# A change to a kernel

A Trainium2 kernel in Tile. Each change is traced through the code before it is run; then its result is given, and at the end why.

## The inputs

From the reference program:

~~~python
D_MODEL = 1024
BATCH = 1
SEQ = 256
DEPTH = 2
CHUNK = 64
EPS = 1e-6
ROPE_BASE = 10000.0
RET_HEADS = 4
RET_DIM = 128
RET_VDIM = 128
ATT_HEADS = 8
ATT_DIM = 64
ATT_LEFT_CHUNKS = 8
REL_CLIP = 128
REL_SIZE = CHUNK - 1 + REL_CLIP + 1
SB_HEADS = 16
SB_DIM = 64
SB_BLOCK = 128
N_EXPERTS = 16
N_GROUPS = 4
TOP_K = 2
D_EXPERT = 512
N_EVEN = (DEPTH + 1) // 2
N_ODD = DEPTH // 2
RET_W = RET_HEADS * RET_DIM
RET_VW = RET_HEADS * RET_VDIM
ATT_W = ATT_HEADS * ATT_DIM
EVEN_IN = 2 * RET_W + 2 * RET_VW + 3 * ATT_W
EVEN_MIX = RET_VW + ATT_W
EVEN_SPLITS = (RET_W, 2 * RET_W, 2 * RET_W + RET_VW, 2 * RET_W + 2 * RET_VW,
               2 * RET_W + 2 * RET_VW + ATT_W, 2 * RET_W + 2 * RET_VW + 2 * ATT_W)
SB_W = SB_HEADS * SB_DIM
ODD_IN = 3 * SB_W
HEAD_DIM = 64
ROPE_DIM = HEAD_DIM // 4
ROPE_THETA = 500000.0
Q_BLOCK = 128
FOX_HEADS = D_MODEL // (2 * HEAD_DIM)
NSA_HEADS = D_MODEL // (2 * HEAD_DIM)
NSA_KV_GROUPS = 2
NSA_HPG = NSA_HEADS // NSA_KV_GROUPS
def setup_inputs(seed=0):
    out = dict(first_inputs(seed))
    for name, value in second_inputs(seed + 1).items():
        if name != "x":
            out[name + "_2"] = value
    return out
def setup_inputs(seed=0):
    import zlib
    import numpy as np
    out = dict(_drawn_inputs(seed))
    spreads = {}
    factors = {'att_q_norm_g': 8.0,
     'att_k_norm_g': 3.837,
     'ev_cmp_pos_k_2': 29.431,
     'ev_cmp_pos_v_2': 4.089,
     'od_lambda_2': 8.0,
     'od_subln_g_2': 64.0,
     'att_rel_bias': 3.241}
    for name, (base, spread) in spreads.items():
        noise = np.random.default_rng([zlib.crc32(name.encode()), seed]).standard_normal(out[name].shape)
        drawn = base * np.exp(spread * noise) if base else spread * noise
        out[name] = __import__('jax').numpy.asarray(drawn.astype(out[name].dtype))
    for name, factor in factors.items():
        out[name] = (out[name] * factor).astype(out[name].dtype)
    return out
~~~

## The kernel

This version passes the check below. Parts that the changes do not touch are left out, as marked.

~~~python
import math
from collections import deque
from contextlib import ExitStack, contextmanager
import numpy as np
import concourse.bass as bass
import concourse.tile as tile
from concourse import mybir
from concourse._compat import with_exitstack
F32 = mybir.dt.float32
F32R = mybir.dt.float32r
BF16 = mybir.dt.bfloat16
I32 = mybir.dt.int32
# ... lines 13 to 17 left out
P = 128
D = 1024
S = 256
# ... lines 21 to 29 left out
FIRST = 2
# ... lines 31 to 56 left out
def shape_constants():
# ... lines 58 to 63 left out
    keep, ko = _pack([
# ... lines 65 to 67 left out
        ("before", np.tile(np.concatenate([np.arange(4)[None, :] > np.arange(4)[:, None],
                                           np.arange(4)[None, :] < np.arange(4)[:, None]], axis=1).reshape(1, 32), (P, 1))),
# ... lines 70 to 72 left out
        ("slots", np.tile(np.arange(1, 257), (P, 1))),
# ... lines 74 to 87 left out
    t = np.arange(S)
# ... lines 89 to 106 left out
    return {"keep": keep, "masks": masks, "sums": sums, "first": first, "hot": np.ascontiguousarray(hot)}, ko, fo
class Net:
    def __init__(self, ctx, tc, I, C, ko, fo):
        self.tc, self.nc, self.I, self.C = tc, tc.nc, I, C
# ... lines 111 to 114 left out
        self.ring = en(tc.tile_pool(name="ring", bufs=RING))
        self.hl = en(tc.tile_pool(name="hl", bufs=HL))
        self.sp = en(tc.tile_pool(name="sp", bufs=2))
        self.htp = en(tc.tile_pool(name="ht", bufs=1))
# ... lines 119 to 124 left out
        self.stream, self.split_units, self.raws, self.live, self.hold = deque(), deque(), {}, 0, False
# ... lines 126 to 132 left out
    def phase(self, name, ring=0, shared=False):
# ... lines 134 to 150 left out
    def bank(self, shape, name="bk", dt=F32):
# ... lines 152 to 156 left out
        elif len(shape) == 4:
# ... lines 158 to 182 left out
        return pool.tile(shape, F32, tag="hTlo" if pool is self.htp else "w", name="w")
# ... lines 184 to 197 left out
    def plan_rows(self, W, ks=None):
# ... lines 199 to 208 left out
    def plan_out(self, W, order=None):
# ... lines 210 to 235 left out
        I = self.I
# ... lines 237 to 419 left out
    def hT_tiles(self):
        return (self.htp.tile([P, KD, S], F32R, tag="hThi", name="hThi"),
                self.htp.tile([P, KD, S], F32R, tag="hTlo", name="hTlo"))
# ... lines 423 to 431 left out
    def norm_cols(self, ps, hT, t, k0, A=None, B=None, both=False):
# ... lines 433 to 440 left out
        if B is None:
            f = self.sp.tile([P, 4, P], F32, tag="e1", name="hTf")
# ... lines 443 to 454 left out
        f = self.sp.tile([P, 4, P], F32, tag="e1", name="hTf")
# ... lines 456 to 503 left out
    def spread(self, ap, rs, scale=1.0):
        ps = self.bank([P, S], name="rsb")
# ... lines 506 to 508 left out
        R = ap.tile([P, S], F32, name="rsb")
# ... lines 510 to 533 left out
    def start(self):
        nc, I = self.nc, self.I
        self.kt = self.gp.tile([P, self.C["keep"].shape[1]], F32, name="kt")
# ... lines 537 to 552 left out
        cc = self.sp.tile([8, P], F32, tag="gt", name="cc")
        o, r, n = self.ko["inv2"]
        self.dma(cc, I["c"].rearrange("o (k p) -> (o k) p", p=P))
        self.dma(self.kt[:, 0:o + n], self.C["keep"][:, 0:o + n])
# ... lines 557 to 559 left out
    def biases(self):
        I = self.I
        v = self.sp.tile([P, P], F32, tag="e2", name="v1")
# ... lines 563 to 570 left out
    def vectors(self, ap):
        nc, I = self.nc, self.I
# ... lines 573 to 576 left out
        self.dma(self.kt[:, o:], self.C["keep"][:, o:])
# ... lines 578 to 598 left out
        mk = self.sp.tile([P, 4 * P], F32, tag="e2", name="mk")
# ... lines 600 to 621 left out
    def ada(self, n, aside=False):
        nc, I = self.nc, self.I
        for l, w, half in [self.ada_todo.popleft() for _ in range(n)]:
# ... lines 625 to 628 left out
            if aside:
                row = self.sp.tile([P, 512], F32, tag="gt", name="adarow")
            else:
                ps = self.bank([P, 512], name="ada")
            for r in range(2):
                raw = self.ada_raw.popleft() if self.ada_raw else self.ada_part(l, w, half, r)
                for j in range(4):
# ... lines 636 to 639 left out
                    elif r + j == 0:
# ... lines 641 to 644 left out
            if not aside:
                row = self.sp.tile([P, 512], F32, tag="gt", name="adarow")
# ... lines 647 to 676 left out
    def out_start(self, oT, W, ks, parts, order=None):
# ... lines 678 to 720 left out
    def add_gated(self, gate):
        nc = self.nc
        def done(t, ps):
            for c in range(2):
                tmp = self.sp.tile([P, 512], F32, tag="gt" if t else "e2", name="gt2")
# ... lines 726 to 730 left out
    def post_norm(self, ps, t, gbc, rs=None, out=None):
# ... lines 732 to 738 left out
        for c in range(2):
            tmp.append(self.sp.tile([P, 512], F32, tag="e2", name="gt2"))
# ... lines 741 to 782 left out
    def p_T(self, ap, p, bufs=2):
# ... lines 784 to 812 left out
    def rel_setup(self, ap):
        nc, I = self.nc, self.I
# ... lines 815 to 822 left out
        rbT = self.sp.tile([96, 2, 8], F32, tag="gt", name="rbT")
# ... lines 824 to 827 left out
        ext = self.sp.tile([8, 384], F32, tag="gt", name="rbE")
# ... lines 829 to 831 left out
    def mixer0(self):
        nc, I = self.nc, self.I
        W = I["even_w_in"][0]
        fo = self.fo
        with self.phase("m0") as ap:
            oT = ap.tile([P, KD, S], F32R, name="oTh"), ap.tile([P, KD, S], F32R, name="oTl")
# ... lines 838 to 874 left out
            def rotated(dst):
                def evac(t, ps):
                    v = ps.rearrange("p (h two d) -> p h two d", h=4, two=2)
                    t1 = self.sp.tile([P, 4, 2, 64], F32, tag="e1", name="e1")
                    t2 = self.sp.tile([P, 4, 2, 64], F32, tag="e2", name="e2")
# ... lines 880 to 893 left out
            def normed(i, g, scale):
                def evac(t, ps):
                    sq = self.sp.tile([P, 512], F32, tag="e1", name="e1")
# ... lines 897 to 902 left out
                    qn = self.sp.tile([P, 8, 64], F32, tag="e2", name="e2")
                    nc.vector.tensor_tensor(qn, ps.rearrange("p (h d) -> p h d", h=8),
                                            r.unsqueeze(2).to_broadcast([P, 8, 64]), op=ALU.mult)
                    if not att:
                        att["qk"] = self.sp.tile([P, 2, 4, S], F32, tag="xn", name="aqk", bufs=1)
# ... lines 908 to 969 left out
            for t in range(2):
                sq = self.sp.tile([P, 512], F32, tag="e1", name="e1")
# ... lines 972 to 975 left out
                g = self.sp.tile([P, 4, 128], F32, tag="e2", name="e2")
# ... lines 977 to 1003 left out
            def out(h):
# ... lines 1005 to 1007 left out
                o = self.bank([P, S], name="ao")
# ... lines 1009 to 1017 left out
    def router(self, l):
# ... lines 1019 to 1021 left out
        rwa = self.sp.tile([P, KD, NE], F32, tag="gt", name="rwa")
        self.rwp = self.sp.tile([P, KD, 2, NE], F32R, tag="e1", name="rwp")
# ... lines 1024 to 1027 left out
        rwb = self.sp.tile([P, KD, NE], F32, tag="gt", name="rwb")
# ... lines 1029 to 1033 left out
    def moe(self, l):
        nc, I, tc = self.nc, self.I, self.tc
# ... lines 1036 to 1038 left out
        with self.phase(f"moe{l}", MOE_RING, True) as mp:
# ... lines 1040 to 1046 left out
            kept = self.sp.tile([P, 4, 256], F32R, tag="gate", name="kept")
# ... lines 1048 to 1054 left out
            def logits(t):
# ... lines 1056 to 1060 left out
                lg[t] = self.sp.tile([2 * NE, P], F32, tag="gt", name="lg")
# ... lines 1062 to 1079 left out
            for t in range(2):
                scored(t)
            self.warm(WARM[2])
            nc.scalar.activation(sc, sc, AF.Sigmoid)
            parts(1)
            sel = mp.tile([P, 2, 16], F32, name="sel")
            V.tensor_tensor(sel, sc, rbias.unsqueeze(1).to_broadcast([P, 2, 16]), op=ALU.add)
            def rank(val, n, nm):
                c = self.sp.tile([P, n, 4, 8], F32, tag="gt", name=nm + "c")
                own = val.unsqueeze(3).to_broadcast([P, n, 4, 4])
                other = val.unsqueeze(2).to_broadcast([P, n, 4, 4])
                V.tensor_tensor(c[:, :, :, 0:4], other, own, op=ALU.is_gt)
                V.tensor_tensor(c[:, :, :, 4:8], other, own, op=ALU.is_ge)
                m = self.k("before").rearrange("p (a b) -> p a b", a=4).unsqueeze(1).to_broadcast([P, n, 4, 8])
                V.tensor_tensor(c, c, m, op=ALU.mult)
                r = mp.tile([P, n, 4], F32, name=nm + "r")
                V.tensor_reduce(r, c, axis=AX.X, op=ALU.add)
                return r
            sel4 = sel.rearrange("p t (g e) -> p (t g) e", e=4)
            pair = mp.tile([P, 8, 6], F32, name="pair")
            V.tensor_tensor(pair[:, :, 0:3], sel4[:, :, 0:3], sel4[:, :, 1:4], op=ALU.add)
            V.tensor_tensor(pair[:, :, 3:5], sel4[:, :, 0:2], sel4[:, :, 2:4], op=ALU.add)
            V.tensor_tensor(pair[:, :, 5:6], sel4[:, :, 0:1], sel4[:, :, 3:4], op=ALU.add)
            gs = mp.tile([P, 2, 4], F32, name="gs")
            V.tensor_reduce(gs.rearrange("p t g -> p (t g)"), pair, axis=AX.X, op=ALU.max)
            re = rank(sel4, 8, "e")
            rg = rank(gs, 2, "g")
            V.tensor_scalar(re, re, 1.5, None, op0=ALU.is_lt)
            pick = mp.tile([P, 2, 16], BF16, name="pick")
            V.scalar_tensor_tensor(pick.rearrange("p t (g e) -> p (t g) e", e=4),
                                   rg.rearrange("p t g -> p (t g)").unsqueeze(2).to_broadcast([P, 8, 4]), 0.5, re,
                                   op0=ALU.is_lt, op1=ALU.mult)
            pr = self.bank([P, 2, 16], name="pr")
            ones = self.b16["ones"]
            mm(pr[:, 0, :], self.b16["lexc"], pick[:, 0, :], start=True, stop=True)
            mm(pr[:, 1, :], ones, pick[:, 0, :], start=True, stop=False)
            mm(pr[:, 1, :], self.b16["lexc"], pick[:, 1, :], start=False, stop=True)
            rk = mp.tile([P, 2, 16], F32, name="rk")
            V.scalar_tensor_tensor(rk, pr, 1.0, pick, op0=ALU.add, op1=ALU.mult)
            pc = self.bank([1, 16], name="pc")
            mm(pc, ones[:, 0:1], pick[:, 0, :], start=True, stop=False)
            mm(pc, ones[:, 0:1], pick[:, 1, :], start=False, stop=True)
            self.warm(WARM[3])
            cnt = mp.tile([1, 8], F32, name="cnt")
            V.tensor_reduce(cnt, pc.rearrange("p (a b) -> p a b", b=2), axis=AX.X, op=ALU.max)
            for p in range(FIRST):
                V.tensor_tensor(cnt[:, 7:8], cnt[:, p:p + 1], cnt[:, 7:8], op=ALU.max)
            cnti = mp.tile([1, 8], I32, name="cnti")
            V.tensor_copy(cnti, cnt)
            cs = mp.tile([P, 2, 16], F32, name="cs")
            V.tensor_tensor(cs, sc, pick, op=ALU.mult)
            den = mp.tile([P, 2], F32, name="den")
            V.tensor_reduce(den, cs, axis=AX.X, op=ALU.add)
            V.reciprocal(den, den)
            V.tensor_tensor(cs, cs, den.unsqueeze(2).to_broadcast([P, 2, 16]), op=ALU.mult)
            ch = mp.tile([P, 2, 16], F32R, name="ch")
            cl = mp.tile([P, 2, 16], F32R, name="cl")
            self.split(cs, ch, cl)
            def hot(ps, c0, n):
                m, ohs = 2 * len(ps), []
                io = slots[:, c0:c0 + n].unsqueeze(1).to_broadcast([P, m, n])
                for t in range(2):
                    if m == 4:
                        oh = kept[:, t, :].rearrange("p (e s) -> p e s", e=m)
                    else:
                        oh = mp.tile([P, m, n], F32R, tag=f"oh{m}{t}", name="oh")
                    e = rk[:, t, 2 * ps[0]:2 * ps[0] + m].unsqueeze(2).to_broadcast([P, m, n])
                    V.tensor_tensor(oh, e, io, op=ALU.is_equal)
                    ohs.append(oh.rearrange("p e s -> p (e s)"))
                return ohs
            def gather(oh, hg, k0=0, k1=KD):
                n = hg.shape[2]
                per = min(512 // n, 4)
                for b0 in range(k0, k1, per):
                    ph = self.bank([P, per, n], name="ph")
                    for b in range(per):
                        for i, (t, xx) in enumerate(((0, xh), (0, xl), (1, xh), (1, xl))):
                            pin(mm(ph[:, b, :], xx[:, t, 128 * (b0 + b):128 * (b0 + b) + 128], oh[t],
                                   start=i == 0, stop=i == 3))
                    for b in range(per):
                        k = b0 + b
                        nc.scalar.activation(hg[:, k, :], ph[:, b, :], AF.Identity,
                                             scale=A[:, k:k + 1], bias=B[:, k:k + 1])
            def places(oh, p, r, keep=True):
                pS = self.bank([P, 256], name="pS")
                pw = self.bank([P, 16], name="pw")
                for t in range(2):
                    self.tr(pS[:, 128 * t:128 * t + 128], oh[t].bitcast(F32))
                    mm(pw, oh[t], ch[:, t, :], start=t == 0, stop=False)
                    mm(pw, oh[t], cl[:, t, :], start=False, stop=t == 1)
                if keep:
                    Sm = kept[:, 3 if r else 2, :]
                    ws = mp.tile([P, 1], F32, tag="ws", name="ws", bufs=3)
                else:
                    Sm = self.sp.tile([P, 256], F32R, tag="e1", name="Sma")
                    ws = mp.tile([P, 1], F32, tag="wsa", name="wsa")
                nc.scalar.copy(Sm, pS)
                m = 32 if r else 64
                for i in range(P // m):
                    e = 2 * p + i % 2
                    nc.scalar.copy(ws[m * i:m * i + m, :], pw[m * i:m * i + m, e:e + 1])
                return Sm, ws
            def up(p, W):
                new = p % 2 == 0
                if new:
                    hg = self.sp.tile([P, KD, 256], F32, tag="xn", name="hg", bufs=1)
                    self.first = hot((p, p + 1), 0, 64), hg
                    gather(*self.first, 0, 4)
                oh, hg = self.first
                q = slice(128 * (p % 2), 128 * (p % 2) + 128)
                pg = self.bank([P, 512], name="pg")
                pu = self.bank([P, 512], name="pu")
                for w, pp in ((W[0], pg), (W[1], pu)):
                    for k in range(KD):
                        if new and w is W[0] and k == 4:
                            gather(oh, hg, 4, 8)
                        for j in range(2):
                            pin(mm(pp[64 * j:64 * j + 64, :], hg[:, k, q][:, 64 * j:64 * j + 64], w[j][k // 4][:, k % 4, :],
                                   start=k == 0, stop=k == KD - 1, tile_position=(0, 64 * j)))
                if self.pending:
                    self.pending()
                Sm, ws = places([oh[t][:, q] for t in range(2)], p, 0)
                hd = self.sp.tile([P, 512], F32, tag="e1", name="hd")
                nc.scalar.activation(hd, pg, AF.Silu)
                V.tensor_tensor(hd, hd, pu, op=ALU.mult)
                pt = self.bank([P, 4, P], name="hT")
                for k in range(4):
                    self.tr(pt[:, k, :], hd[:, 128 * k:128 * k + 128])
                hidT = self.sp.tile([P, 4, P], F32, tag="e2", name="hidT")
                V.tensor_copy(hidT, pt)
                return hidT, Sm, ws
            def scatter(py, t, c, Sm, eh, el):
                mm(py, Sm, eh, start=True, stop=False)
                mm(py, Sm, el, start=False, stop=True)
                xs = self.x[:, t, 512 * c:512 * c + 512]
                V.tensor_tensor(xs, xs, py, op=ALU.add)
            def down(W, hidT, Sm, ws, last=False):
                eo = self.htp.tile([P, 4, 512], F32R, tag="hThi", name="eo")
                po = [self.bank([P, 512], name="po") for c in range(2)]
                for k0 in (0, 2):
                    for c in range(2):
                        for k in range(k0, k0 + 2):
                            for j in range(2):
                                pin(mm(po[c][64 * j:64 * j + 64, :], hidT[:, k, 64 * j:64 * j + 64],
                                       W[2][j][k // 2][:, k % 2, 512 * c:512 * c + 512], start=k == 0, stop=k == 3,
                                       tile_position=(0, 64 * j)))
                eh, el = [eo[:, c, :] for c in range(2)], [eo[:, 2 + c, :] for c in range(2)]
                order = [(c, t) for c in range(2) for t in range(2)]
                def back(n=4):
                    for c, t in [order.pop(0) for i in range(n)]:
                        scatter(self.bank([P, 512], name="py"), t, c, Sm[:, 128 * t:128 * t + 128], eh[c], el[c])
                for c in range(2):
                    cs = slice(512 * c, 512 * c + 512)
                    of = self.sp.tile([P, 512], F32, tag="gt", name="of")
                    V.scalar_tensor_tensor(of, po[c], ws, gate[:, cs], op0=ALU.mult, op1=ALU.mult)
                    if last and c:
                        back(1)
                    nc.scalar.copy(eh[c], of)
                    lo = V.tensor_tensor(el[c], of, eh[c].bitcast(F32), op=ALU.subtract)
                    if last:
                        pin(lo)
                    if last and c == 0:
                        self.table("natural_log_exp_and_others")
                self.pending = back
                if last:
                    back(3)
                    if l:
                        self.split_ahead(PRE)
            def more_up(p, r, W, hidT, keep):
                oh = hot((p,), 32 + 32 * r, 32)
                hg = self.sp.tile([P, KD, 64], F32, tag="e1", name="hga")
                gather(oh, hg)
                pp = self.bank([P, 512], name="pgu")
                for gu in ((0, 1),) if W else ((0,), (1,)):
                    w = W[:2] if W else [weights(src, 512, p, self.spare) if c in gu else None
                                         for c, src in enumerate(("exp_w_gate", "exp_w_up"))]
                    for k in range(KD):
                        for c in gu:
                            for j in range(2):
                                i = 2 * c + j
                                mm(pp[32 * i:32 * i + 32, :], hg[:, k, 32 * j:32 * j + 32], w[c][j][k // 4][:, k % 4, :],
                                   start=k == 0, stop=k == KD - 1, tile_position=(0, 32 * i))
                twice = self.sp.tile([P, 2, 2, 64], F32R, tag="gt", name="ohd")
                for t in range(2):
                    V.tensor_copy(twice[:, t], oh[t].unsqueeze(1).to_broadcast([P, 2, 64]))
                Sm, ws = places([twice[:, t].rearrange("p c s -> p (c s)") for t in range(2)], p, r, keep)
                hd = self.sp.tile([P, 512], F32, tag="gt", name="hda")
                nc.scalar.copy(hd, pp)
                pt = self.bank([P, 4, P], name="hT")
                for k in range(4):
                    self.tr(pt[:, k, :], hd[:, 128 * k:128 * k + 128])
                nc.scalar.activation(hidT, pt[:, :, 0:64], AF.Silu)
                V.tensor_tensor(hidT, hidT, pt[:, :, 64:128], op=ALU.mult)
                return Sm, ws
            def more_down(p, W, hidT, Sm, ws, own=False):
                po = self.bank([P, 512], name="po")
                w = W[2] if W else weights("exp_w_down", 256, p, self.spare)
                for k in range(4):
                    for i in range(4):
                        j, c = i % 2, i // 2
                        mm(po[32 * i:32 * i + 32, :], hidT[:, k, 32 * j:32 * j + 32],
                           w[j][k // 2][:, k % 2, 512 * c:512 * c + 512], start=k == 0, stop=k == 3,
                           tile_position=(0, 32 * i))
                of = self.sp.tile([P, 512], F32, tag="gt", name="of")
                for c in range(2):
                    h = slice(64 * c, 64 * c + 64)
                    V.scalar_tensor_tensor(of[h, :], po[h, :], ws[h, :], gate[h, 512 * c:512 * c + 512], op0=ALU.mult,
                                           op1=ALU.mult)
                if own:
                    eh, el = (self.sp.tile([P, 512], F32R, tag="e1", name="eoa") for i in range(2))
                else:
                    eo = self.htp.tile([P, 4, 512], F32R, tag="hThi", name="eo")
                    eh, el = eo[:, 0, :], eo[:, 1, :]
                self.split(of, eh, el)
                for c in range(2):
                    h = slice(64 * c, 64 * c + 64)
                    for t in range(2):
                        scatter(self.bank([P, 512], name="py"), t, c, Sm[h, 128 * t:128 * t + 128], eh[h, :], el[h, :])
            def rounds(p, r, W):
                if r < 7:
                    with tc.If(count > 32 + 32 * r):
                        if p == 7 and r == 1:
                            self.spare = [self.slot([P, 2048]) for i in range(4)]
                        for pp, w in [(p, W)] + [(e, None) for e in range(FIRST if p == 7 else 0)]:
                            hidT = self.sp.tile([P, 4, 64], F32, tag="gt", name="hidTa")
                            Sm, ws = more_up(pp, r, w, hidT, False)
                            more_down(pp, w, hidT, Sm, ws)
                        rounds(p, r + 1, W)
            engines = (mybir.EngineType.PE, mybir.EngineType.DVE, mybir.EngineType.Activation)
            def weights(src, step, p, into=None):
                w = I[src][l, 2 * p], I[src][l, 2 * p + 1]
                n = w[0].shape[1]
                into = [t.rearrange("p (k n) -> p k n", n=n) for t in into or [self.slot([P, 2048]) for i in range(4)]]
                cut = [(j, k0) for k0 in range(0, w[0].shape[0], step) for j in range(2)]
                t = [self.fetch(raw, w[j][k0:k0 + step, :]) for raw, (j, k0) in zip(into, cut)]
# ... lines 1315 to 1335 stand in the diff
                    down(W, *own, True)
    def mixer1(self):
        nc, I = self.nc, self.I
        W = I["odd_w_in"][0]
        V, Sc = nc.vector, nc.scalar
        mm = nc.tensor.matmul
        with self.phase("m1", 1) as ap:
            oT = ap.tile([P, KD, S], F32R, name="oTh"), ap.tile([P, KD, S], F32R, name="oTl")
            hT = self.norm_T(self.x, *self.scale_shift(1, 0))
            part = {}
            nuinc = ap.tile([P, P], F32R, name="nuinc")
            nones = ap.tile([P, P], F32R, name="nones")
            def dense(g):
                qkv = self.room()[:, 0:1536].rearrange("p (i b s) -> p i b s", i=3, b=2)
                part[g] = qT, kT, v = [qkv[:, i] for i in range(3)]
                yield from self.lin_rows(hT, W[:, 2048 + 256 * g:2304 + 256 * g], lambda t, ps: self.copy(v[:, t, :], ps))
                yield from self.lin_cols(hT, W[:, 256 * g:256 * g + 256],
                                         lambda b, ps: Sc.activation(qT[:, b, :], ps, AF.Copy, scale=0.125))
                yield from self.lin_cols(hT, W[:, 1024 + 256 * g:1280 + 256 * g], lambda b, ps: self.copy(kT[:, b, :], ps))
            st = {}
            us = self.sp.tile([P, 5, 384], F32, tag="xn", name="us", bufs=1)
            def scores(i):
                if i % 4 == 0:
                    self.drain()
                    if i < 12:
                        self.todo.append(dense(i // 4 + 1))
                    else:
                        self.todo.append(self.out_start(oT, I["odd_w_out"][0], 6, [(0, 0), (0, 1), (1, 0)]))
                b, m = 64 * (i % 2), i % 4 // 2
                qT, kT, _ = part[i // 4]
                q, k = qT[b:b + 64, m, :], kT[b:b + 64, m, :]
                z = self.bank([P, 384], name="z")
                mm(z[:, 0:256], k[:, 0:128], q, start=True, stop=False)
                mm(z[:, 256:384], k[:, 128:256], q[:, 128:256], start=False, stop=False)
                self.add_mask(z, "stick")
                u = us[:, i % 5, :]
                V.tensor_scalar(u, z, 60.0, None, op0=ALU.min)
                Sc.activation(u, u, AF.Exp)
                Sc.activation(u, u, AF.Ln, bias=1.0)
                V.tensor_tensor(u, u, z, op=ALU.max)
                uh = ap.tile([P, 384], F32R, tag="uh", name="uh", bufs=2)
                ul = ap.tile([P, 384], F32R, tag="ul", name="ul", bufs=2)
                self.split(u, uh, ul)
                st[i] = z, uh, ul
            def sums(i):
                z, *uu = st[i]
                for u in uu:
                    mm(z[:, 0:256], nuinc, u[:, 0:256], start=False, stop=False, skip_group_check=True)
                    mm(z[:, 128:256], nones, u[:, 256:384], start=False, stop=False, skip_group_check=True)
                    mm(z[:, 256:384], nuinc, u[:, 256:384], start=False, stop=u is uu[1], skip_group_check=True)
                a = ap.tile([P, 384], F32, tag="a", name="a", bufs=2)
                Sc.activation(a, z, AF.Exp)
                st[i] = a
            def out(i):
                b, a = 64 * (i % 2), st[i]
                if i % 2 == 0:
                    st["o"] = self.bank([P, 256], name="so")
                o, v = st["o"], part[i // 4][2]
                vs = slice(64 * (i % 4), 64 * (i % 4) + 64)
                mm(o[b:b + 64, :], v[:, 0, vs], a[:, 0:256], start=True, stop=False, tile_position=(0, b))
                mm(o[b:b + 64, 128:256], v[:, 1, vs], a[:, 256:384], start=False, stop=True, tile_position=(0, b))
                if i % 2:
                    Sc.copy(oT[0][:, i // 2, :], o)
                    V.tensor_tensor(oT[1][:, i // 2, :], o, oT[0][:, i // 2, :].bitcast(F32), op=ALU.subtract)
                    self.ready = i // 2 + 1
            pin = self.tc.keep_in_program_order
            first = self.sp.tile([P, 2, P], F32, tag="e2", name="sums")
            pin(nc.gpsimd.dma_start(first, self.C["sums"][:, P:].rearrange("p (i q) -> p i q", i=2)))
            self.run(dense(0))
            self.flush()
            self.along(self.ada(8, True), ADA1)
            pin(V.tensor_copy(nones, first[:, 0, :]))
            pin(V.tensor_copy(nuinc, first[:, 1, :]))
            self.pipe(16, (scores, sums, out), 1.1)
            self.drain()
            self.settle()
            self.router(1)
            self.out_end(self.add_gated(self.gate[1, 2]), False)
    def rope_setup(self):
        nc = self.nc
# ... lines 1416 to 1447 left out
    def rope_rows(self, view, t, nh):
# ... lines 1449 to 1451 left out
        a = self.sp.tile([P, 4, nh, 8], F32, tag="e2", name="rope")
# ... lines 1453 to 1458 left out
    def mixer2(self):
        nc, I = self.nc, self.I
        V, Sc, G = nc.vector, nc.scalar, nc.gpsimd
        mm = nc.tensor.matmul
        W = I["ev_w_in_2"][0]
        with self.phase("m2") as ap:
# ... lines 1465 to 1473 left out
            nqT = ap.tile([P, 4, S], F32, name="nqT")
            kT2 = ap.tile([P, 2, S], F32, name="kT2")
# ... lines 1476 to 1479 left out
            fall = ap.tile([72, S], F32R, name="fall")
# ... lines 1481 to 1491 left out
            def dense(g):
                c0 = 256 * g
                if not fx:
                    fx["qk"] = self.sp.tile([P, 2, 4, S], F32, tag="xn", name="fqk", bufs=1)
# ... lines 1496 to 1510 left out
            def prepared(t):
# ... lines 1512 to 1515 left out
                qs = self.sp.tile([P, 4, 2, 64], F32, tag="gt", name="qs")
# ... lines 1517 to 1531 left out
            def forget():
# ... lines 1533 to 1542 left out
                pg = self.bank([72, S], name="fall")
# ... lines 1544 to 1549 left out
            def compressed():
# ... lines 1551 to 1557 left out
                pp = self.bank([P, 2, 16], name="posT")
                for i in range(2):
                    self.tr(pp[:, i, :], pos[:, i, :])
                V.tensor_copy(posT, pp)
                for i, (nm, c0) in enumerate((("k", 520), ("v", 648))):
# ... lines 1563 to 1568 left out
                    Y[nm] = self.sp.tile([P, 16, 2, 16], F32, tag="e1", name="Y")
# ... lines 1570 to 1581 left out
                for nm in "kv":
# ... lines 1583 to 1588 left out
                    part.append(self.sp.tile([P, P], F32, tag="e2", name="cpart"))
# ... lines 1590 to 1611 left out
                rep = self.sp.tile([P, 2, 4, 16], F32, tag="e2", name="rep")
# ... lines 1613 to 1639 left out
                pt = self.bank([P, S], name="csT")
# ... lines 1641 to 1655 left out
            def nout(i):
# ... lines 1657 to 1659 left out
                if br == 0:
                    cz["o"] = self.bank([P, S], name="no")
# ... lines 1662 to 1682 left out
            def out(h):
                if h % 2 == 0:
                    return
                o = self.bank([P, S], name="fo")
# ... lines 1687 to 1696 left out
            oT = ap.tile([P, KD, S], F32R, name="oTh"), ap.tile([P, KD, S], F32R, name="oTl")
# ... lines 1698 to 1705 left out
    def mixer3(self):
        nc, I = self.nc, self.I
        V, Sc, G = nc.vector, nc.scalar, nc.gpsimd
        mm = nc.tensor.matmul
        W = I["od_w_in_2"][0]
        lam_init = 0.8 - 0.6 * math.exp(-0.3 * 1)
        with self.phase("m3") as ap:
# ... lines 1713 to 1729 left out
            def dense(g):
                qT = ap.tile([P, 2, S], F32, tag="qT", name="qT", bufs=2)
                kT = ap.tile([P, 2, S], F32, tag="kT", name="kT", bufs=2)
                v = ap.tile([P, 2, 256], F32, tag="v", name="v", bufs=2)
                part[g] = qT, kT, v
                def rotated(dst, sc):
                    def evac(t, ps):
                        rows = self.sp.tile([P, 256], F32, tag="e1", name="e1")
# ... lines 1738 to 1774 left out
            def out(h):
# ... lines 1776 to 1785 left out
                def turn():
                    ps = self.bank([P, S], name="trr")
# ... lines 1788 to 1796 left out
            oT = ap.tile([P, KD, S], F32R, name="oTh"), ap.tile([P, KD, S], F32R, name="oTl")
# ... lines 1798 to 1819 left out
    def cross(self, l):
        nc, I = self.nc, self.I
        V, Sc = nc.vector, nc.scalar
        mm = nc.tensor.matmul
        with self.phase(f"ca{l}") as ap:
            kT, v = self.kv[:, 0], self.kv[:, 1]
            qT = ap.tile([P, 2, S], F32, name="qT")
            keys = self.memory_keys(l)
            hT, fs = self.norm_raw(ap, self.sand(l, 2),
                               (ap.tile([P, KD, S], F32R, name="hTh"), ap.tile([P, KD, S], F32R, name="hTl")),
                                   lambda t, hT: (next(keys), next(keys)))
            self.run(keys)
            oT = ap.tile([P, 2, S], F32R, name="oTh"), ap.tile([P, 2, S], F32R, name="oTl")
# ... lines 1833 to 1871 left out
            for t in range(2):
                oo = self.sp.tile([P, 512], F32, tag="e1", name="e1")
# ... lines 1874 to 1881 left out
    def ffn(self, l, out=None):
        nc, I = self.nc, self.I
        V, Sc = nc.vector, nc.scalar
        mm = nc.tensor.matmul
        with self.phase(f"ff{l}", 2) as ap:
# ... lines 1887 to 1907 left out
            fh = ap.tile([P, 2, S], F32R, name="fh")
            fl = ap.tile([P, 2, S], F32R, name="fl")
# ... lines 1910 to 1921 left out
            def up(f):
                pp = self.bank([P, 2, 256], name="pgu")
                for i, W in enumerate((wg, wu)):
                    wh, wl = self.unit(W)
                    for k in range(KD):
                        self.mm3(pp[:, i, :], (wh[:, k, :], wl[:, k, :]), (hi[:, k, :], lo[:, k, :]), k == 0, k == KD - 1)
                    self.free()
                g = ap.tile([P, 256], F32, tag="g", name="g", bufs=3)
                if not rsb:
                    rsb.append(self.spread(ap, rs))
                V.tensor_tensor(g, pp[:, 0, :], rsb[0], op=ALU.mult)
                Sc.activation(g, g, AF.Silu)
                V.tensor_tensor(g, g, pp[:, 1, :], op=ALU.mult)
                gh = ap.tile([P, 256], F32R, tag="gh", name="gh", bufs=6)
                gl = ap.tile([P, 256], F32R, tag="gl", name="gl", bufs=6)
                self.split(g, gh, gl)
                act[f] = gh, gl
            def down(f, t, cc=(0, 1)):
                if t == 0:
                    act[f] += self.unit(wd)
                gh, gl, wh, wl = act[f]
                ts = slice(128 * t, 128 * t + 128)
                for c in cc:
                    cs = slice(512 * c, 512 * c + 512)
                    self.mm3(y[t][c], (gh[:, ts], gl[:, ts]), (wh[:, 0, cs], wl[:, 0, cs]), f == 0, f == nf - 1,
                             f >= late)
                if t and 1 in cc:
                    self.free()
            late = nf - 4
            for f in range(2, nf + 1):
                if f == 2:
                    turned(0)
                if f < nf:
                    up(f)
                if f == 2:
                    turned(1)
                if f == nf:
                    down(late, 1)
                for d in ((0, 1) if f == 2 else (f - 1,)):
                    down(d, 0)
                    if d < late:
                        down(d, 1)
            self.post_norm(y[0], 0, gbc, (rs, rsd), out)
            self.hold = True
            for c in range(2):
                for f in range(late + 1, nf):
                    down(f, 1, (c,))
            self.post_norm(y[1], 1, gbc, (rs, rsd), out)
@with_exitstack
def tile_net(ctx, tc, I, C, ko, fo, out, stages=None):
    nc = tc.nc
    net = Net(ctx, tc, I, C, ko, fo)
    on = lambda s: stages is None or s in stages
# ... lines 1975 to 1992 left out
    with net.shared("x1"):
        if on("mix1"):
            net.mixer1()
        elif on("moe1"):
# ... lines 1997 to 2025 left out
    arrays, I = {}, {}
# ... lines 2027 to 2029 left out
        I[name] = nc.dram_tensor(f"in_{name}", a.shape, mybir.dt.from_np(a.dtype), kind="ExternalInput").ap()
# ... lines 2031 to 2040 left out
~~~

## The check

Each version is built for the chip and then run in the instruction-level simulator with its race detector on. The run must end, and the outputs must be finite and agree with the reference within bounds. A version can fail by a data race, a semaphore race, a deadlock, NaN or inf, wrong values, a read of memory that it has not written, or a refusal by the build. The simulator fills memory that was never written with NaN and refuses most reads of bytes that still belong to an earlier tile. Tile gives a tile its slot at its first write; tiles of one tag take their slots in the order in which the code first writes them, while other ready work may be reordered; a deadlock over slots is found when the kernel is built.

## Change 1, to the kernel above

~~~diff
--- before.py
+++ after.py
@@ -1315,21 +1315,20 @@
                 return t[0::2], t[1::2]
             for p in range(8):
                 W = [weights("exp_w_gate", 512, p), weights("exp_w_up", 512, p), weights("exp_w_down", 256, p)]
-                if p >= FIRST:
-                    count = nc.values_load(cnti[0:1, p:p + 1], min_val=0, max_val=S,
-                                           engines=engines + (mybir.EngineType.SP,) * (p == 7))
-                own = up(p, W)
                 if p < FIRST:
-                    down(W, *own)
-                elif p < 7:
-                    hidT = self.sp.tile([P, 4, 64], F32, tag="e2", name="hidTb")
+                    down(W, *up(p, W))
+                    continue
+                count = nc.values_load(cnti[0:1, p:p + 1], min_val=0, max_val=S,
+                                       engines=engines + (mybir.EngineType.SP,) * (p == 7))
+                if p < 7:
                     with tc.If(count > 64):
-                        Sm, ws = more_up(p, 1, W, hidT, True)
+                        hidT = self.sp.tile([P, 4, 64], F32, tag="gt", name="hidTa")
+                        Sm, ws = more_up(p, 1, W, hidT, False)
+                        more_down(p, W, hidT, Sm, ws)
                         rounds(p, 2, W)
-                    down(W, *own)
-                    with tc.If(count > 64):
-                        more_down(p, W, hidT, Sm, ws, True)
+                    down(W, *up(p, W))
                 else:
+                    own = up(p, W)
                     rounds(p, 1, W)
                     self.turn, self.nload = [self.ring] * RING, 0
                     self.resume()
~~~

### Trace

**Step 1. The diff in order.** There is one hunk, the expert-pair loop of `moe`.
- For `p < FIRST` (p = 0, 1): `down(W, *up(p, W))` then `continue`. The `values_load` moves behind that test.
- For p = 2..6: `tc.If(count > 64)` now stands before `up(p, W)`. It allocates `hidT` under tag "gt" (before: "e2", `hidTb`), calls `more_up` with keep False (before True), and calls `more_down` without own (before `own=True`, in a second If after `down`). Buffers taken: "gt" and "e1" in `sp` (2 slots each), "wsa", "oh20" and "oh21" in `mp`, "hThi" in `htp` (1 slot), and PSUM banks ph, pgu, pS, pw, hT, po and py.
- After the If: `down(W, *up(p, W))`.
- For p = 7: `own = up(p, W)` moves into the else branch, before `rounds(p, 1, W)`.

**Step 2. p = 0 and 1.** The old body for these trips was `own = up(p, W)` and `down(W, *own)`. The new line evaluates `up` first and then calls `down`, so the instructions come in the same order. `count` was not loaded for these trips before either. These trips are unchanged.

**Step 3. The counts.** `count` is read at `tc.If(count > 64)` and inside `rounds` as `count > 32 + 32 * r`. For p = 2 the load precedes both. `cnti` is written by `V.tensor_copy(cnti, cnt)` long before. The p = 7 load still adds SP, and `rounds(7, 1, W)` follows it. Every read of `count` has its writer.

**Step 4. "gt" inside the If.** Could `hidT`, `twice`, `hd` and `of` need more than two slots? A slot is taken at first write, so the order of first writes counts. In `more_up`, `twice` is written first (slot 0, both t) and `hd` next by `nc.scalar.copy(hd, pp)` (slot 1). `hidT` is third, by `nc.scalar.activation(hidT, pt[:, :, 0:64], AF.Silu)`. By then the last readers of `twice`, the transposes and matmuls in `places`, have been written, so slot 0 can be released. Then `of` in `more_down` needs slot 1, whose `hd` was last read by the four `self.tr(pt[:, k, :], ...)`. Two slots suffice; `rounds` runs the same sequence with `hidTa`, and the accounting here closes by itself.

**Step 5. "e1" inside the If.** `hga` is [P, 8, 64] F32, 2 KiB per partition, and its readers are the matmuls into `pp`. `Sma` is written after them and lives until the scatters of `more_down`. With own False, `more_down` takes nothing from "e1". Two slots hold both. In the next `up`, `hd` in "e1" follows. This tag closes.

**Step 6. keep False.** `ws` takes tag "wsa" and `Sm` takes "e1" instead of `kept[:, 3, :]`. With r = 1, m = 32, so the loop writes partitions 0, 32, 64 and 96 in blocks of 32: all 128 rows of `ws` are written before `more_down` reads `ws[h, :]`. `Sm` is written whole from `pS`, whose halves come from the two transposes. Nothing is read unwritten. `kept[:, 2, :]`, which still holds the previous pair's `Sm`, is not touched inside the If.

**Step 7. "hThi" inside the If.** With own False, `more_down` runs `eo = self.htp.tile([P, 4, 512], F32R, tag="hThi", name="eo")`, and the first write comes from `self.split(of, eh, el)`. The pool is `self.htp = en(tc.tile_pool(name="ht", bufs=1))`: one slot. Who holds it at that point?

Trip p = 0: `up(0)` and `down(0)`. `down` writes its own `eo` (call it E0) under "hThi", builds `eh` and `el`, and, `last` being False, does no scatter. It only stores `self.pending = back`. The scatter matmuls that read E0 are written when the next `up` reaches `if self.pending: self.pending()`.

Trip p = 1: `up(1)` runs E0's `back`, four scatters, eight matmuls. Then `down(1)` writes E1 into the one slot after E0's readers, and stores a new `back`.

Trip p = 2, new order: the If comes first. `more_up` does not call `self.pending`; neither does `more_down`. So E1's eight reading matmuls (`mm(py, Sm, eh, ...)` and `mm(py, Sm, el, ...)`) have not been written yet. `more_down` now asks for E1's slot for its own `eo` (call it F2). The slot is released when all accessors of E1 are done, and those are written only in `up(2)`, after the If and after F2's first write.

**Step 8. How the old order met this.** Old p = 2: `own = up(p, W)` first, so E1's `back` was written before either If. `rounds(p, 2, W)`, which uses "hThi", came before `down`, when no `eo` was pending. After `down(2)` had stored its pending `back`, the second If used `more_down(..., True)`, whose `eh` and `el` come from "e1" and not from "hThi". The removed `True` and the removed early `up` were what kept "hThi" clear.

**Step 9. Can the scheduler escape the cycle?** Could E1's scatters be lifted before the If as other ready work? Tile schedules an If as a discrete unit, and the code inside does not interleave with code outside. The scatters are written behind that unit; F2's write inside it waits for E1's release, and the release waits for instructions behind the unit. The scatters need banks, `kept[:, 2, :]` and E1, all ready, so lifting across the whole If is not ruled out by data. But they are traced after a control-flow region that already requests the slot, and no printed line moves them ahead of it. On the written order, F2 waits for E1's release and E1's release waits for code behind F2: a cycle over the one slot. Such a cycle does not depend on `count`, since both sides exist when the kernel is built.

**Step 10. The middle and last trips.** For p = 3..6 the same meeting occurs: E(p-1) is pending at the If. `rounds(p, 2, W)` nested in it asks for "hThi" too. For p = 7, `up(7)` runs E6's `back` before `rounds(7, 1, W)`, and `down(W, *own, True)` follows, so that trip is clear.

**Step 11. Remaining places.** At odd p, `hg` ("xn") and its one-hots in `kept[:, 0:2, :]` stay live across the If; `hot` with one pair has m = 2 and uses "oh20" and "oh21", so they survive. `W` is fetched before the If and still read by `up` and `down` after it; `rounds(p, 2, W)` for p below 7 takes no new ring slots. The sums into `self.x` may be added in another order, which only changes rounding.

**Step 12. Weighing.** Counts, tags "gt" and "e1", `ws` and `Sm` all close. The one open point is "hThi": first met at p = 2, while the pending scatter of pair 1 still owns the only slot. Tile will not overwrite E1 silently, so neither a stale read nor wrong values should come first. The forecast is a deadlock over slots, found when the kernel is built. The residual doubt is that the scheduler lifts the scatters ahead of the If.

Verdict before the run: it deadlocks (chance of passing: 9 in 100).

### Result

The version deadlocked.

~~~text
DeadlockException: Deadlock detected!
Tile w_3231 (needed by I-3235, InstDMACopy from kernel.py::185) is waiting for a slot of tag 'w' (without tag= or offset=, a tile's tag is its name) of pool 'hl' (bufs=6); all of that tag's slots are held by w_2152, w_2153, w_2154, w_2159, w_2160, w_2161.
Tile w_4244 (needed by I-4248, InstDMACopy from kernel.py::185) is waiting for a slot of tag 'w' (without tag= or offset=, a tile's tag is its name) of pool 'moe0_ring' (bufs=2); all of that tag's slots are held by w_2162, w_2167.
Tile w_4246 (needed by I-4250, InstDMACopy from kernel.py::185) is waiting for a slot of tag 'hTlo' of pool 'ht' (bufs=1); all of that tag's slots are held by w_2168.
Tile w_3230 (needed by I-3234, InstDMACopy from kernel.py::185) is waiting for a slot of tag 'w' (without tag= or offset=, a tile's tag is its name) of pool 'x0' (bufs=3); all of that tag's slots are held by w_2151, w_2169, w_2170.
Tile w_4253 (needed by I-4257, InstDMACopy from kernel.py::185) is waiting for a slot of tag 'w' (without tag= or offset=, a tile's tag is its name) of pool 'ring' (bufs=5); all of that tag's slots are held by w_3221, w_3222, w_3223, w_3224, w_3229.
Tile eo_2316 (needed by I-2187, BassTileConditionalBlock from kernel.py::1324) is waiting for a slot of tag 'hThi' of pool 'ht' (bufs=1); all of that tag's slots are held by eo_2124.
If the tiles on a line above must be live at the same time, raise bufs= for their tag or give some of them another tag.
  line 2036, in kernel: with tile.TileContext(nc, schedule_with_timeline_sim=True) as tc:
~~~

## Trying a fix

Step 7 found it: `eo_2124` is its E1, holding the only "hThi" slot, and `eo_2316` its F2, which the conditional block I-2187 needs. The five lines of `w` tiles are prefetches stalled behind that block. The pending `back` must be written before the If, once.

~~~diff
--- before.py
+++ after.py
@@ -1322,4 +1322,7 @@
                                        engines=engines + (mybir.EngineType.SP,) * (p == 7))
                 if p < 7:
+                    if self.pending:
+                        self.pending()
+                        self.pending = None
                     with tc.If(count > 64):
                         hidT = self.sp.tile([P, 4, 64], F32, tag="gt", name="hidTa")
~~~

Before each If of p = 2 to 6, the eight scatter matmuls now read the earlier `eo`, so its slot can be released. Clearing `pending` keeps `up` from popping the empty `order` list; `down` sets it again, and `up(7)` still serves pair 6. Inside the If, "gt" and "e1" follow the sequence that `rounds` already passes. The remaining risk is a second slot wait, likely among banks or weights, hidden by the first; it weighs little. Chance of passing: 86 in 100.

The patched version passed the check.

The passing run confirms that the cycle over "hThi" is gone and that no second one follows; nothing was run on a chip. The patch cures the fault. It gives up deferring the previous pair's scatters past the matmuls of `up` for p = 2 to 6. "must be written before the If" is too strong: an If that takes no "hThi" slot would also do. "prefetches stalled behind that block" rests on left-out lines.

## Why change 1 failed

Tile frees a slot once every access to its tile is done, and a conditional is scheduled as one unit. So a conditional must not need a slot whose last readers are written after it and cannot be scheduled ahead of it; the rule comes from Tile, the order from the code. Before the change, `up` wrote those readers ahead of both conditionals, and the `True` passed for `own` kept the later one off the one-slot tag.

On a chip. The build stops while the instructions are being ordered, so no program exists and nothing reaches a chip.

The trace in hindsight. The forecast was right. Step 7 decided it, and step 8 rightly named the dropped `True` and the moved `up` as the lost protection.

One sentence of step 9 is too wide: `scatter` also adds into `self.x`, which the scatters inside the If write first, so the adds could not be lifted ahead of the If; only the matmuls that read E1 were free of that dependency. Step 9 also counts their banks as ready, but each scatter takes a bank from `self.bank([P, 512], name="py")`, as the scatters inside the If do, and tiles of one tag are first written in the order of the code; which tag `bank` gives stands in left-out lines. The doubt in step 9, whether the scatters could be lifted, rested on a guess about the scheduler; the message settles that they were not. The failing build did not reach the meeting at p = 3..6 in step 10; the patched version writes the pending scatters ahead of the If on those trips too.

To carry over. When a block moves ahead of a call that also flushes deferred work, list the tiles that work still has to read, and check that the moved block, conditionals included, does not need a slot that those tiles still hold.
